# Second feed-forward block: a fixed interleave of the unit and quad streams, earlier weight prefetch and weight sums, a delay before hidden-tile transposes; softmax scaling on another engine

A Trainium2 kernel in Tile, reviewed for correctness before it was run.

## The reference

~~~python
import jax, jax.numpy as jnp
from jax import lax
import numpy as np
D_MODEL = 2048
BATCH = 1
SEQ = 256
DEPTH = 1
GRID_W = 64
CTX_LEN = 256
HEAD_DIM = 128
MIX_WIDTH = D_MODEL
ATT_HEADS = MIX_WIDTH // 2 // HEAD_DIM
KV_HEADS = ATT_HEADS // 4
GROUP = ATT_HEADS // KV_HEADS
M_HEADS = (MIX_WIDTH - ATT_HEADS * HEAD_DIM) // HEAD_DIM
ATT_Q_W = ATT_HEADS * HEAD_DIM
KV_W = KV_HEADS * HEAD_DIM
M_W = M_HEADS * HEAD_DIM
N_GATES = 4 * M_HEADS
PROJ_WIDTH = ATT_Q_W + 2 * KV_W + 4 * M_W + N_GATES
SPLIT_POINTS = (ATT_Q_W, ATT_Q_W + KV_W, ATT_Q_W + 2 * KV_W, ATT_Q_W + 2 * KV_W + 2 * M_W,
                ATT_Q_W + 2 * KV_W + 3 * M_W, ATT_Q_W + 2 * KV_W + 4 * M_W)
AXIS_DIM = HEAD_DIM // 2
ROPE_THETA = 10000.0
Q_BLOCK = 128
MLSTM_CHUNK = 64
CONV_K = 5
D_FF = 256 * ((8 * D_MODEL // 3 + 255) // 256)
N_MOD = 9
RMS_EPS = 1e-6
kernel_name = 'hybrid_gqa_mlstm_macaron_dit_layer'
def rms_norm(x, g):
    xf = x.astype(jnp.float32)
    y = xf * lax.rsqrt(jnp.mean(xf * xf, axis=-1, keepdims=True) + RMS_EPS)
    return (y * g.astype(jnp.float32)).astype(x.dtype)
def adaln(x, g, mod, i):
    return rms_norm(x, g) * (1 + mod[:, i + 1, None, :]) + mod[:, i, None, :]
def half_step_ffn(x, mod, i, g, w_up, w_down):
    h = adaln(x, g, mod, i)
    a, b = jnp.split(h @ w_up, 2, axis=-1)
    return x + 0.5 * mod[:, i + 2, None, :] * ((jax.nn.silu(a) * b) @ w_down)
def axial_rope_tables(rows):
    row = jnp.repeat(jnp.arange(rows), GRID_W).astype(jnp.float32)
    col = jnp.tile(jnp.arange(GRID_W), rows).astype(jnp.float32)
    inv = jnp.power(ROPE_THETA, -jnp.arange(0, AXIS_DIM, 2, dtype=jnp.float32) / AXIS_DIM)
    ang_r = row[:, None] * inv[None, :]
    ang_c = col[:, None] * inv[None, :]
    return (jnp.cos(ang_r), jnp.sin(ang_r), jnp.cos(ang_c), jnp.sin(ang_c))
def rotate_half(x, cos, sin):
    x1, x2 = jnp.split(x, 2, axis=-1)
    c, s = cos[:, None, :], sin[:, None, :]
    return jnp.concatenate([x1 * c - x2 * s, x2 * c + x1 * s], axis=-1)
def apply_axial_rope(x, rope):
    cr, sr, cc, sc = rope
    xr, xcol = jnp.split(x.astype(jnp.float32), 2, axis=-1)
    return jnp.concatenate([rotate_half(xr, cr, sr), rotate_half(xcol, cc, sc)], axis=-1).astype(x.dtype)
def short_conv(x, w, b):
    y = lax.conv_general_dilated(x, w[:, None, :].astype(x.dtype), window_strides=(1,),
                                 padding=[(CONV_K // 2, CONV_K // 2)],
                                 dimension_numbers=('NWC', 'WIO', 'NWC'),
                                 feature_group_count=x.shape[-1])
    return y + b
def mixer_projections(h, w_in, q_gain, k_gain, conv_w, conv_b, gate_b, rope):
    B, T, _ = h.shape
    aq, ak, av, mqk, mv, mo, gt = jnp.split(h @ w_in, SPLIT_POINTS, axis=-1)
    aq = rms_norm(aq.reshape(B, T, ATT_HEADS, HEAD_DIM), q_gain)
    ak = rms_norm(ak.reshape(B, T, KV_HEADS, HEAD_DIM), k_gain)
    if rope is not None:
        aq = apply_axial_rope(aq, rope)
        ak = apply_axial_rope(ak, rope)
    av = av.reshape(B, T, KV_HEADS, HEAD_DIM)
    mq, mk = jnp.split(jax.nn.silu(short_conv(mqk, conv_w, conv_b)), 2, axis=-1)
    mq = mq.reshape(B, T, M_HEADS, HEAD_DIM)
    mk = mk.reshape(B, T, M_HEADS, HEAD_DIM) * HEAD_DIM ** -0.5
    mv = mv.reshape(B, T, M_HEADS, HEAD_DIM)
    mo = jax.nn.sigmoid(mo)
    gt = (gt.astype(jnp.float32) + gate_b.astype(jnp.float32)).reshape(B, T, 4, M_HEADS)
    ig_f = gt[:, :, 0]
    lf_f = jax.nn.log_sigmoid(gt[:, :, 1])
    ig_b = gt[:, :, 2]
    lf_b = jax.nn.log_sigmoid(gt[:, :, 3])
    return (aq, ak, av), (mq, mk, mv, mo, ig_f, lf_f, ig_b, lf_b)
def attend(q, k, v):
    s = jnp.einsum('bqhgd,bkhd->bhgqk', q, k, preferred_element_type=jnp.float32) * HEAD_DIM ** -0.5
    p = jax.nn.softmax(s, axis=-1).astype(v.dtype)
    return jnp.einsum('bhgqk,bkhd->bqhgd', p, v)
def latent_attention(q, k_all, v_all):
    B, T = q.shape[:2]
    qb = q.reshape(B, T // Q_BLOCK, Q_BLOCK, KV_HEADS, GROUP, HEAD_DIM).swapaxes(0, 1)
    out = lax.map(lambda blk: attend(blk, k_all, v_all), qb)
    return out.swapaxes(0, 1).reshape(B, T, ATT_Q_W)
def mlstm_chunk(carry, inp):
    C0, n0, m0 = carry
    q, k, v, ig, lf = inp
    L = q.shape[2]
    b = jnp.cumsum(lf, axis=-1)
    lower = jnp.tril(jnp.ones((L, L), dtype=bool))
    d_log = jnp.where(lower, b[..., :, None] - b[..., None, :] + ig[..., None, :], -jnp.inf)
    inter = b + m0[..., None]
    m = jnp.maximum(inter, jnp.max(d_log, axis=-1))
    s = jnp.einsum('bhld,bhsd->bhls', q, k) * jnp.exp(d_log - m[..., None])
    a = jnp.exp(inter - m)
    num = jnp.einsum('bhls,bhsd->bhld', s, v) + a[..., None] * jnp.einsum('bhld,bhde->bhle', q, C0)
    den = jnp.abs(jnp.sum(s, axis=-1) + a * jnp.einsum('bhld,bhd->bhl', q, n0))
    h = num / jnp.maximum(den, jnp.exp(-m))[..., None]
    g = b[..., -1:] - b + ig
    total = b[..., -1] + m0
    m_new = jnp.maximum(total, jnp.max(g, axis=-1))
    wg = jnp.exp(g - m_new[..., None])
    decay = jnp.exp(total - m_new)
    C_new = decay[..., None, None] * C0 + jnp.einsum('bhs,bhsd,bhse->bhde', wg, k, v)
    n_new = decay[..., None] * n0 + jnp.einsum('bhs,bhsd->bhd', wg, k)
    return (C_new, n_new, m_new), h
def mlstm_scan(q, k, v, ig, lf, state):
    B, T, H, d = q.shape
    nc = T // MLSTM_CHUNK
    def chunks(a):
        a = a.astype(jnp.float32).reshape((B, nc, MLSTM_CHUNK) + a.shape[2:])
        return jnp.moveaxis(jnp.moveaxis(a, 3, 2), 1, 0)
    state, h = lax.scan(mlstm_chunk, state, (chunks(q), chunks(k), chunks(v), chunks(ig), chunks(lf)))
    h = jnp.moveaxis(jnp.moveaxis(h, 0, 1), 2, 3).reshape(B, T, H, d)
    return h, state
def mlstm_bidir(q, k, v, ig_f, lf_f, ig_b, lf_b, s_f, s_b):
    h_f, s_f = mlstm_scan(q, k, v, ig_f, lf_f, s_f)
    flip = lambda a: jnp.flip(a, axis=1)
    h_b, s_b = mlstm_scan(flip(q), flip(k), flip(v), flip(ig_b), flip(lf_b), s_b)
    return (h_f + flip(h_b)).astype(q.dtype), s_f, s_b
def mixer_output(att, hm, mo, m_gain, w_out):
    B, T = att.shape[:2]
    hm = rms_norm(hm, m_gain.reshape(M_HEADS, HEAD_DIM)) * mo.reshape(B, T, M_HEADS, HEAD_DIM)
    return jnp.concatenate([att.reshape(B, T, ATT_Q_W), hm.reshape(B, T, M_W)], axis=-1) @ w_out
def setup_inputs(seed: int = 0) -> dict:
    key = jax.random.key(seed)
    ks = jax.random.split(key, 20)
    D = D_MODEL
    nrm = lambda k, shape, scale: jax.random.normal(k, shape, jnp.float32) * scale
    f_bias = jnp.linspace(3.0, 6.0, M_HEADS, dtype=jnp.float32)
    gate_sel = jnp.array([0.0, 1.0, 0.0, 1.0], jnp.float32)
    gate_b = (nrm(ks[16], (DEPTH, 4, M_HEADS), 0.1)
              + gate_sel[None, :, None] * f_bias[None, None, :]).reshape(DEPTH, N_GATES)
    return {
        'x': nrm(ks[0], (BATCH, SEQ, D), 1.0),
        'c': nrm(ks[1], (BATCH, D), 1.0),
        'ctx': nrm(ks[2], (BATCH, CTX_LEN, D), 1.0),
        'c_ctx': nrm(ks[3], (D,), 1.0),
        'w_mod': nrm(ks[4], (DEPTH, D, N_MOD * D), 0.5 * D ** -0.5),
        'b_mod': nrm(ks[5], (DEPTH, N_MOD * D), 0.02),
        'g_norm': 1.0 + nrm(ks[6], (DEPTH, 3, D), 0.02),
        'w_ffn1_up': nrm(ks[7], (DEPTH, D, 2 * D_FF), D ** -0.5),
        'w_ffn1_down': nrm(ks[8], (DEPTH, D_FF, D), D_FF ** -0.5),
        'w_ffn2_up': nrm(ks[9], (DEPTH, D, 2 * D_FF), D ** -0.5),
        'w_ffn2_down': nrm(ks[10], (DEPTH, D_FF, D), D_FF ** -0.5),
        'w_in': nrm(ks[11], (DEPTH, D, PROJ_WIDTH), D ** -0.5),
        'q_gain': 1.0 + nrm(ks[12], (DEPTH, HEAD_DIM), 0.02),
        'k_gain': 1.0 + nrm(ks[13], (DEPTH, HEAD_DIM), 0.02),
        'conv_w': nrm(ks[14], (DEPTH, CONV_K, 2 * M_W), CONV_K ** -0.5),
        'conv_b': nrm(ks[15], (DEPTH, 2 * M_W), 0.02),
        'gate_b': gate_b,
        'm_gain': 1.0 + nrm(ks[17], (DEPTH, M_W), 0.02),
        'w_out': nrm(ks[18], (DEPTH, MIX_WIDTH, D), MIX_WIDTH ** -0.5),
        'g_final': 1.0 + nrm(ks[19], (D,), 0.02),
    }
def reference(x, c, ctx, c_ctx, w_mod, b_mod, g_norm, w_ffn1_up, w_ffn1_down, w_ffn2_up, w_ffn2_down,
              w_in, q_gain, k_gain, conv_w, conv_b, gate_b, m_gain, w_out, g_final):
    B, T, _ = x.shape
    ROWS = T // GRID_W
    rope = axial_rope_tables(ROWS)
    silu_c = jax.nn.silu(c)
    silu_cc = jax.nn.silu(c_ctx)[None, :]
    zero_state = (jnp.zeros((B, M_HEADS, HEAD_DIM, HEAD_DIM), jnp.float32),
                  jnp.zeros((B, M_HEADS, HEAD_DIM), jnp.float32),
                  jnp.zeros((B, M_HEADS), jnp.float32))
    xl, xc = x, ctx
    for l in range(DEPTH):
        mod_l = (silu_c @ w_mod[l] + b_mod[l]).reshape(B, N_MOD, D_MODEL)
        mod_c = (silu_cc @ w_mod[l] + b_mod[l]).reshape(1, N_MOD, D_MODEL)
        xl = half_step_ffn(xl, mod_l, 0, g_norm[l, 0], w_ffn1_up[l], w_ffn1_down[l])
        xc = half_step_ffn(xc, mod_c, 0, g_norm[l, 0], w_ffn1_up[l], w_ffn1_down[l])
        hl = adaln(xl, g_norm[l, 1], mod_l, 3)
        hc = adaln(xc, g_norm[l, 1], mod_c, 3)
        mix = (w_in[l], q_gain[l], k_gain[l], conv_w[l], conv_b[l], gate_b[l])
        (aq_l, ak_l, av_l), m_l = mixer_projections(hl, *mix, rope)
        (aq_c, ak_c, av_c), m_c = mixer_projections(hc, *mix, None)
        hm_c, st_f, st_b = mlstm_bidir(*m_c[:3], *m_c[4:], zero_state, zero_state)
        hm_l, _, _ = mlstm_bidir(*m_l[:3], *m_l[4:], st_f, st_b)
        att_l = latent_attention(aq_l, jnp.concatenate([ak_c, ak_l], axis=1),
                                 jnp.concatenate([av_c, av_l], axis=1))
        xl = xl + mod_l[:, 5, None, :] * mixer_output(att_l, hm_l, m_l[3], m_gain[l], w_out[l])
        xl = half_step_ffn(xl, mod_l, 6, g_norm[l, 2], w_ffn2_up[l], w_ffn2_down[l])
        if l + 1 < DEPTH:
            Bc, Tc = aq_c.shape[:2]
            att_c = attend(aq_c.reshape(Bc, Tc, KV_HEADS, GROUP, HEAD_DIM), ak_c, av_c)
            xc = xc + mod_c[:, 5, None, :] * mixer_output(att_c, hm_c, m_c[3], m_gain[l], w_out[l])
            xc = half_step_ffn(xc, mod_c, 6, g_norm[l, 2], w_ffn2_up[l], w_ffn2_down[l])
    return rms_norm(xl, g_final)
_drawn_inputs = setup_inputs
def setup_inputs(seed=0):
    import zlib
    import numpy as np
    out = dict(_drawn_inputs(seed))
    spreads = {}
    factors = {'b_mod': 3.204,
     'g_norm': 8.0,
     'q_gain': 8.0,
     'k_gain': 8.0,
     'conv_b': 64.0,
     'm_gain': 64.0,
     'g_final': 8.395,
     'conv_w': 4.446}
    for name, (base, spread) in spreads.items():
        noise = np.random.default_rng([zlib.crc32(name.encode()), seed]).standard_normal(out[name].shape)
        drawn = base * np.exp(spread * noise) if base else spread * noise
        out[name] = __import__('jax').numpy.asarray(drawn.astype(out[name].dtype))
    for name, factor in factors.items():
        out[name] = (out[name] * factor).astype(out[name].dtype)
    return out
~~~

## The kernel before

This version passed the check below.

Parts that the change does not touch are left out, as marked.

~~~python
from contextlib import ExitStack
import numpy as np
import concourse.bass as bass
import concourse.tile as tile
from concourse import mybir
from concourse._compat import with_exitstack
F32 = mybir.dt.float32
F32R = mybir.dt.float32r
BF16 = mybir.dt.bfloat16
FP8 = mybir.dt.float8e5
AF = mybir.ActivationFunctionType
ALU = mybir.AluOpType
AX = mybir.AxisListType
PSUM = bass.MemoryType.PSUM
DRAM = bass.MemoryType.DRAM
P = 128
D = 2048
KT = D // P
T = 256
HD = 128
NH = 8
NKV = 2
GRID_W = 64
D_FF = 256 * ((8 * D // 3 + 255) // 256)
NF = D_FF // P
NPRE = 3
WAIT = 3
N_IDLE = 4
N_HID = 3
PACE = (4, 2), (12, 13), (19, 19), (27, 28), (35, 37), (41, 44), (49, 51), (56, 54), (62, 61), (67, 70), (70, 76), (71, 85), (76, 96)
PACE += (83, 102), (87, 109), (91, 118), (94, 130), (97, 144), (101, 152), (107, 163), (110, 170), (128, 181)
BLOCKS2 = tuple((k, k + 4) for k in range(0, 16, 4))
BLOCKS = ((0, 1), (1, 2)) + tuple((k, k + 2) for k in range(2, 16, 2))
FB = 4
CB = 512
NCB = D // CB
EPS = 1e-6
ISQ = HD ** -0.5
CTX, LAT = 0, 1
PAIRS = (((0, 0), (0, 1), (1, 1)), ((0, 0), (1, 0), (1, 1)))
AQ0, AK0, AV0, MQ0, MK0, MV0, MO0, GT0 = 0, 1024, 1280, 1536, 2560, 3584, 4608, 5632
@with_exitstack
def tile_layer(ctx: ExitStack, tc: tile.TileContext, I: dict, out: bass.AP):
    nc = tc.nc
    pool = lambda **k: tc.tile_pool(**k)
# ... lines 46 to 50 left out
    dr = ctx.enter_context(pool(name="dr", bufs=1, space=DRAM))
    edge = ctx.enter_context(pool(name="edge", bufs=1, side="right"))
    edge.tile([P, 56], F32, name="edge")
    def bank():
        return ps["mm"].tile([P, 512], F32, tag="mm", name="mm")
    def tbank():
        return ps["tr"].tile([P, 512], F32, tag="tr", name="tr")
# ... lines 58 to 67 left out
    ident = cst.tile([P, P], F32, name="ident")
    ones = cst.tile([P, P], F32, name="ones")
    mhalf = cst.tile([P, 16], F32, name="mhalf")
# ... lines 71 to 76 left out
    vecs = cst.tile([P, 9 * KT + 3 * KT + 16 * 5 + 16], F32, name="vecs")
# ... lines 78 to 81 left out
    def raw_tile(n=2048):
        t = wp.tile([P, 2048], F32, tag="raw", name="raw", bufs=3)
        return t if n == 2048 else t[:, :n]
    def split(raw, n=2048):
        half = n // 2
        parts = []
        for h in range(2):
            hi = wp.tile([P, 1024], F32R, tag="hi", name="hi", bufs=4)[:, :half]
            lo = wp.tile([P, 1024], F32R, tag="lo", name="lo", bufs=4)[:, :half]
# ... lines 91 to 97 left out
        return at
    beside = {"load": iter(()), "part": iter(())}
    def load_split(src, n=2048):
        raw = raw_tile(n)
        nc.sync.dma_start(raw, src)
        wt = split(raw, n)
        next(beside["load"], None)
        return wt
    def mm3(out_ap, sh, sl, mh, ml, first, last, skip=False):
        tensor[0].matmul(out_ap, sh, mh, start=first, stop=False, skip_group_check=skip)
        tensor[0].matmul(out_ap, sh, ml, start=False, stop=False, skip_group_check=skip)
        tensor[0].matmul(out_ap, sl, mh, start=False, stop=last, skip_group_check=skip)
    def rsqrt_mean(ss, n, width=1):
        r = sm.tile([P, 16], F32, tag="rstd", name="rstd", bufs=4)[:, :width]
        nc.gpsimd.tensor_scalar(r, ss, 1.0 / n, EPS, op0=ALU.mult, op1=ALU.add)
        nc.gpsimd.tensor_tensor(r, r, mhalf[:, :width], op=ALU.pow)
        return r
    def sumsq(dst, x, n=512):
        junk = sm.tile([P, 512], BF16, tag="junk", name="junk", bufs=1)
        scalar[0].activation(junk[:, :n], x, AF.Square, accum_out=dst)
    def normalised(x, ss4, act=False):
        s1 = sm.tile([P, 1], F32, tag="s1", name="s1")
        nc.vector.tensor_reduce(s1, ss4, axis=AX.X, op=ALU.add)
        r = rsqrt_mean(s1, D)
        if act:
            nc.scalar.activation(x, x, AF.Copy, scale=r)
        else:
            nc.vector.tensor_scalar(x, x, r, None, op0=ALU.mult)
    def sumsq4(x):
        ss4 = sm.tile([P, 4], F32, tag="ss4", name="ss4", bufs=4)
# ... lines 128 to 133 left out
    sm.tile([P, 16], F32, name="smpad", bufs=1)
    cc = sm.tile([32, P], F32, tag="gr", name="cc")
    tc.keep_in_program_order(nc.sync.dma_start(cc, I["cc"]))
    nc.scalar.activation(cc, cc, AF.Silu)
    SC = cst.tile([P, 3, 2, KT], F32, name="SC")
    SH = cst.tile([P, 3, 2, KT], F32, name="SH")
    cst.tile([P, 48], F32, name="cstpad")
    mod_rows = {i: dr.tile([2, D], F32, name=f"mod{i}") for i in (2, 5, 8)}
    mT = cst.tile([P, 9, 2, KT, 2], F32, name="mT")
    ccd = dr.tile([2, D], F32, name="ccd")
# ... lines 144 to 155 left out
    def mod_items(items, load, raws, n_raws, cB, junk, pace, half=None):
# ... lines 157 to 168 left out
        for n, (i, kt, h) in enumerate(items):
            if cB.half(h) != half:
                half = cB.half(h)
                cB.load(half)
                waits += WAIT
            while done < np.interp(n, *zip((0, 0), *pace)) + waits:
                done += 1
                step()
# ... lines 177 to 190 left out
    class Beside:
        def __init__(self, sp, i0, i1, tiles, pace):
            self.cB = sp.tile([P, 1024], F32, name="cBl", bufs=1)
# ... lines 194 to 222 left out
        def close(self, limit):
            while self.n < limit or self.due:
                if self.n < limit and self.n in self.slots:
                    self.one()
                else:
                    self.finish(*self.due.pop(0)[1:])
        def steps(self):
            half = None
            while self.n < len(self.items) or self.due or self.late:
                while self.n < len(self.items):
                    h = self.items[self.n][2]
                    if h != half:
                        half = h
                        conditions({LAT: self.cB}, h, h + 1, (LAT,))
                        self.waits += WAIT
                    if self.n not in self.slots or self.done < np.interp(self.n, *zip((0, 0), *self.pace)) + self.waits:
                        break
                    self.one()
# ... lines 241 to 249 left out
    def mod_end(i, seqs):
        n, q = divmod(i, 3)
        cols = []
        for s in seqs:
            dst = (SH, SC)[q][:, n, s, :] if q < 2 else sm.tile([P, KT], F32, tag="gv", name="gv")
# ... lines 255 to 260 left out
    def mod_rows_out(i, s, v):
        pg = tbank()
        tc.keep_in_program_order(nc.tensor.transpose(pg[:KT, :P], v, ident))
        gr = sm.tile([KT, P], F32, tag="gr", name="gr")
        nc.vector.tensor_copy(gr, pg[:KT, :P])
        nc.sync.dma_start(mod_rows[i][s, :].rearrange("(k p) -> k p", p=P), gr)
    def gate_bc(gp, i, s, cb, bufs=2):
        g = gp.tile([P, CB], F32, tag="gate", name="gate", bufs=bufs)
# ... lines 269 to 280 left out
    def affine_split(src, n, pairs, hh, hl):
        h = scratch[-1].tile([P, 2, 256], F32, tag="h", name="h", bufs=2)
# ... lines 283 to 290 left out
        vector[0].tensor_tensor(hl, h, hh.bitcast(F32), op=ALU.subtract)
    def steps(it, n=1):
        for _ in range(n):
            next(it, None)
    def drain(it):
        for _ in it:
            pass
    def weave(main, side, every=1, skip=0):
        for n, _ in enumerate(main):
            if n >= skip and (n - skip) % every == every - 1:
# ... lines 301 to 336 left out
    x1d = dr.tile([T, D], F32, name="x1d")
    x2d = dr.tile([T, D], F32, name="x2d")
    hcm = pool(name="hp", bufs=1, side="right")
    hpool = hcm.__enter__()
    hhi = hpool.tile([P, KT, 512], F32R, tag="hh", name="hhi")
    hlo = hpool.tile([P, KT, 512], F32R, tag="hl", name="hlo")
    pre = [[bank(), bank()] for _ in range(NPRE)]
    with pool(name="st", bufs=1) as st:
        scratch.append(st)
        cP = st.tile([P, KT, 32], F32, name="cP")
# ... lines 347 to 352 left out
        cB = st.tile([P, 2, D], F32, name="cB")
        junk = st.tile([P, 1024], BF16, name="junkv")
        onesr = st.tile([32, P], F32R, name="onesr")
        vector[0].tensor_copy(onesr, ones[:32, :])
        cc2 = [st.tile([32, P], F32R, name=f"cc{x}") for x in "hl"]
        nc.scalar.activation(cc2[0], cc, AF.Copy)
        vector[0].tensor_tensor(cc2[1], cc, cc2[0].bitcast(F32), op=ALU.subtract)
        def diagonals(s):
            ms = []
            for x, tag in ((0, "hi"), (1, "lo")):
                for h in range(2):
                    m = wp.tile([P, 1024], F32R, tag=tag, name=tag, bufs=4)[:32]
# ... lines 365 to 379 left out
        def squares(s, t):
            ss4 = sm.tile([P, 4], F32, tag="ss4", name="ss4", bufs=4)
# ... lines 382 to 388 left out
        def factor(ss4):
            s1 = sm.tile([P, 1], F32, tag="s1", name="s1")
            vector[0].tensor_reduce(s1, ss4, axis=AX.X, op=ALU.add)
            r = sm.tile([P, 16], F32, tag="rstd", name="rstd", bufs=4)[:, :1]
# ... lines 393 to 417 left out
        def mod_unit():
            if ready:
                return ready.pop(0)
            raw = st.tile([P, 2048], F32, tag="mraw", name="mraw", bufs=4)
            tc.keep_in_program_order(nc.sync.dma_start(raw, I["w_m0"][next(unit)]))
            return raw
        def mod_sums(i, k0, k1, last=iter(())):
# ... lines 425 to 438 left out
            row = st.tile([P, 256], F32, tag="row", name="row", bufs=3)[:, :n]
# ... lines 440 to 457 left out
        for s in (CTX, LAT):
            for t in range(2):
                x = xs0[s, t] = st.tile([P, D], F32, name=f"xs{s}{t}")
# ... lines 461 to 487 left out
        h0 = st.tile([P, 2, 256], F32, tag="h", name="h", bufs=2)
# ... lines 489 to 539 left out
    hidd = [dr.tile([P, 4, FB, P], F32, name=f"hid{n}") for n in range(NF // FB)]
    NB = NF // FB
# ... lines 542 to 545 left out
    def form(tag, name):
        sp = ft if tag == "t" else fm
        return [sp.tile([P, 2, 8, P], F32R, tag=f"{tag}{x}", name=f"{name}{x}") for x in "hl"]
# ... lines 549 to 564 left out
    chain_ = [chp.tile([P, 2048], F32, name=f"chain{c}") for c in range(2)]
    accum = lambda dst, src: nc.gpsimd.dma_start(dst, src, accum_op=ALU.add)
    with pool(name="f1u", bufs=1) as f1u:
        junk8 = sm.tile([P, 512], BF16, tag="junk", name="junk8", bufs=1).bitcast(FP8)
        cBh = f1u.tile([P, 2, 1024], F32, name="cBh")
        def sraw():
            return f1u.tile([P, 1024], F32, tag="sraw", name="sraw", bufs=2)
        def ca_tile():
            return f1u.tile([P, CB], F32, tag="ca", name="ca", bufs=2)
        def tail(f, pab):
# ... lines 575 to 577 left out
            nc.sync.dma_start(hidd[0][:, :, f, :], sa.rearrange("p (t c) -> p t c", t=4))
        def part(n, ab, c):
            return I["w_up1b"][n - 1, ab, c]
        def first_chain(n, c):
# ... lines 582 to 642 left out
        def turned():
# ... lines 644 to 649 left out
            def staged():
                stg = chp.tile([P, CB], F32, tag="stg", name="stg")
# ... lines 652 to 659 left out
        def c12_tile():
            return f1u.tile([P, CB], F32, tag="c12", name="c12", bufs=2)
        def quad(n, after=lambda step: None):
            X, Y, Z = {}, {}, {}
            ca, cy, cb, ra = {}, {}, {}, {}
            def p1(s):
                ca[s] = ca_tile()
                nc.scalar.activation(ca[s], X[s], AF.Copy)
            def c11(s):
                add(ca[s], Z[s], ca[s])
                nc.scalar.activation(ca[s], ca[s], AF.Silu)
            def kept(s):
                cy[s] = f1u.tile([P, CB], F32, tag="cy", name="cy", bufs=2)
# ... lines 673 to 684 left out
            def c21(s):
# ... lines 686 to 688 left out
                turn.append((n, 2 * s + 1, ca[s]))
            def chained(ab, c):
                return lambda q: accum(chain_[q], part(n, ab, c + q))
            def again(q):
# ... lines 693 to 696 left out
            def loaded(q):
                ra[q] = raw_tile()
                nc.sync.dma_start(ra[q], part(n, 1, 2 + q))
                return ra[q]
            def plain(q):
                r = raw_tile()
                nc.sync.dma_start(r, part(n, 0, 2 + q))
# ... lines 704 to 769 left out
    acc = f1.tile([P, 4, D], F32, name="acc", bufs=1)
    ss1 = {}
    col = lambda t, cb: acc[:, t, cb * CB : (cb + 1) * CB]
    sums = [hpool.tile([P, 4, 2, 1024], F32R, tag=g, name=f"sums{g}") for g in ("hh", "hl")]
    place = {g: sums[q // 4][:, q % 4] for q, g in enumerate(("a11", "a12", "n1", "s4", "s2", "s3", "a22"))}
    def two(name):
        return f1.tile([P, 2, CB], F32, tag="two", name=name)
# ... lines 777 to 816 left out
    LAST = [(CTX, cb) for cb in (1, 3, 0, 2)] + [(LAT, cb) for cb in (2, 0, 3, 1)]
# ... lines 818 to 825 left out
    NP = (NB - 1) // 2
    def pair(p):
# ... lines 828 to 833 left out
        w = lambda m, cb: I["w_dn1"][2 * p + m, cb]
        def put(t, cb, b, first=False):
            if first and p == 0:
                nc.scalar.activation(col(t, cb), b, AF.Copy)
# ... lines 838 to 875 left out
        GATES = {0: 0, 1: 2, 4: 1, 5: 3, 11: 0, 12: 2}
# ... lines 877 to 925 left out
    hhi = hpool.tile([P, KT, 512], F32R, tag="hh", name="hhi")
    hlo = hpool.tile([P, KT, 512], F32R, tag="hl", name="hlo")
    def adaln(s):
        r = sm.tile([P, 16], F32, tag="rstd", name="rstd", bufs=4)[:, :2]
# ... lines 930 to 941 left out
    def last1():
        norm = iter(())
        kept = {}
        for s in (CTX, LAT):
            for i, (_, cb) in [(i, x) for i, x in enumerate(LAST) if x[0] == s]:
# ... lines 947 to 953 left out
                for t in range(2 * s, 2 * s + 2):
# ... lines 955 to 957 left out
                    y = chp.tile([P, CB], F32, tag="stg", name="y")
# ... lines 959 to 962 left out
                    if n == 0 and t == 2 * s:
                        ss1[s] = sm.tile([P, 16], F32, tag="rstd", name="ss8", bufs=4)[:, :8]
# ... lines 965 to 993 left out
    with ExitStack() as mx:
        m1cm = pool(name="m1", bufs=2)
        m1 = m1cm.__enter__()
        one = lambda shape, name, dt=F32, tag="": m1.tile(shape, dt, name=name, bufs=1, tag=tag or name)
# ... lines 998 to 1019 left out
        N_EARLY, N_MIXER = 62, 109
        early2 = one([P, 2, 1024], "early2", tag="mqT")
        tiles = [(mm.tile([P, 1024], F32, name="sr0"), 128)] + [(mm2.tile([P, 1024], F32, name=f"sr{j}"), N_MIXER) for j in (1, 2)]
# ... lines 1023 to 1037 left out
        negMd = dr.tile([NH, 2, T], F32, name="negMd")
        def gates():
# ... lines 1040 to 1069 left out
            MT = m1.tile([NH, 2, 2, P], F32, tag="A", name="MT")
            for d in range(2):
# ... lines 1072 to 1083 left out
                m3 = sm.tile([NH, 1], F32, tag="m3", name="m3")
# ... lines 1085 to 1088 left out
            negM = m1.tile([NH, 2, T], F32, tag="nM", name="negM")
# ... lines 1090 to 1117 left out
        def conv(b, ch, ns):
            y = m1.tile([P, 512], F32, tag="cy", name="cy", bufs=3)[:, : ns * T]
# ... lines 1120 to 1128 left out
        def state(h, kTc):
# ... lines 1130 to 1132 left out
            kn = m1.tile([P, 2, P], F32, tag="kn", name="kn", bufs=1)
            nc.scalar.activation(kn, tb[:, :256].rearrange("p (t d) -> p t d", t=2), AF.Copy)
            vw = m1.tile([P, 2, 2, 130], F32, tag="E", name="vw")
# ... lines 1136 to 1173 left out
        def latents():
            held = {}
            for h in range(NH + 1):
                if h < NH:
                    while ready[0] <= h:
                        yield
                    nM = m1.tile([P, 2, T], F32, tag="nM", name="nM")
# ... lines 1181 to 1186 left out
                    E = m1.tile([P, 2, 3, P], F32, tag="E", name="E")
                    A = m1.tile([P, 2, T], F32, tag="A", name="A")
# ... lines 1189 to 1213 left out
                if h:
                    E, A = held.pop(h - 1)
# ... lines 1216 to 1218 left out
        def heads_out(h, t, E, A):
# ... lines 1220 to 1227 left out
            den = sm.tile([P, 2], F32, tag="den", name="den", bufs=4)
# ... lines 1229 to 1235 left out
        for h in range(NH):
            b = bank()[:, :T]
            for n, _ in enumerate(channels("w_mq", h, T, b)):
                if (h, n) in ((0, 3), (1, 2)):
                    steps(st)
                if n % 2 and (h, n) not in ((1, 1), (1, 3)):
                    steps(lat)
            y = conv(b, h, 1)
            nc.scalar.activation(mqT[:, h, :], y, AF.Silu)
            ready[0] = h + 1
        rope = m1.tile([P, 2, 2, P], F32, tag="cy", name="rope", bufs=3)
# ... lines 1247 to 1262 left out
        def head_norm(b, nh, w, rt_t):
            b3 = b.rearrange("p (h d) -> p h d", d=HD)
            sq = m1.tile([P, 512], F32, tag="cy", name="sq", bufs=3)[:, : nh * HD]
            nc.scalar.activation(sq, b, AF.Square)
            ss = sm.tile([P, 4], F32, tag="hss", name="hss")[:, :nh]
            nc.vector.tensor_reduce(ss, sq.rearrange("p (h d) -> p h d", d=HD), axis=AX.X, op=ALU.add)
            r = rsqrt_mean(ss, HD, nh)
            y = sq
            y3 = y.rearrange("p (h d) -> p h d", d=HD)
            def factored():
                nc.vector.tensor_tensor(y3, y3, r.unsqueeze(2).to_broadcast([P, nh, HD]), op=ALU.mult)
                return y
            if rt_t is None:
                nc.vector.tensor_tensor(y3, b3, gains[:, w, :].unsqueeze(1).to_broadcast([P, nh, HD]), op=ALU.mult)
                return factored()
            xn = m1.tile([P, 512], F32, tag="cy", name="xn", bufs=3)[:, : nh * HD]
# ... lines 1279 to 1337 left out
        kv_steps = evacs(bkv, ev_kv)
        for n, _ in enumerate(project("w_q0", 512, (2, 3), bq[0])):
            steps(kv_steps if n % 2 else lat)
        drain(kv_steps)
        drain(lat)
        queries(1)
        k1 = one([P, 2, 2, T], "k1", F32R, tag="slot1")
# ... lines 1345 to 1351 left out
        def attention(kv):
            items = [(t, g) for t in range(2) for g in range(4)]
            pr, pT, o = {}, {}, {}
            for i in range(len(items) + 2):
                if i < len(items):
# ... lines 1357 to 1360 left out
                    nm = sm.tile([P, 1], F32, tag="nm", name="nm")
                    nc.vector.tensor_reduce(nm, b, axis=AX.X, op=ALU.max)
                    nc.vector.tensor_scalar(nm, nm, -ISQ, None, op0=ALU.mult)
                    p = m1.tile([P, 512], F32, tag="E", name="pr")
                    sd = sm.tile([P, 1], F32, tag="sd", name="sd")
                    nc.scalar.activation(p, b, AF.Exp, scale=ISQ, bias=nm, accum_out=sd)
                    nc.vector.reciprocal(sd, sd)
                    nc.scalar.activation(p, p, AF.Copy, scale=sd)
                    pr[i] = p
                if 0 <= i - 1 < len(items):
                    p = pr.pop(i - 1)
                    tb = tbank()
                    for k in range(4):
                        nc.tensor.transpose(tb[:, k * P : (k + 1) * P], p[:, k * P : (k + 1) * P], ident)
                    pT[i - 1] = m1.tile([P, 512], F32, tag="A", name="pT")
                    nc.scalar.activation(pT[i - 1], tb, AF.Copy)
                if 0 <= i - 2:
# ... lines 1378 to 1381 left out
                    for k in range(4):
                        nc.tensor.matmul(
                            o[t][:, g * P : (g + 1) * P],
                            av[:, k, kv * HD : (kv + 1) * HD],
                            p[:, k * P : (k + 1) * P],
                            start=g == 0 and k == 0,
                            stop=k == 3,
                            skip_group_check=True,
# ... lines 1390 to 1393 left out
        def mlstm_out(c):
            for t in range(2):
                xc = hm[:, t, c * 512 : (c + 1) * 512]
                x3 = xc.rearrange("p (h d) -> p h d", d=HD)
                sq = m1.tile([P, 512], F32, tag="cy", name="msq", bufs=3)
                nc.scalar.activation(sq, xc, AF.Square)
                ss = sm.tile([P, 4], F32, tag="hss", name="mss")
                nc.vector.tensor_reduce(ss, sq.rearrange("p (h d) -> p h d", d=HD), axis=AX.X, op=ALU.add)
                r = rsqrt_mean(ss, HD, 4)
                nc.vector.tensor_tensor(xc, xc, gm[:, t, c * 512 : (c + 1) * 512], op=ALU.mult)
                nc.vector.tensor_tensor(x3, x3, r.unsqueeze(2).to_broadcast([P, 4, HD]), op=ALU.mult)
                yield
        cxs = {}
        def mlstm_cat(c):
            for t in range(2):
# ... lines 1409 to 1412 left out
                cxs[c, t] = m1.tile([P, 512], F32, tag="nM", name="cx")
# ... lines 1414 to 1417 left out
        weave(project("w_o0", 512, (2, 3), bo[0]), q_steps, 4)
        drain(q_steps)
        att = [attention(0), attention(1)]
        o_steps = evacs(bo[0], lambda t, b: ev_o(0, t, b))
        for n, _ in enumerate(project("w_o1", 512, (2, 3), bo[1])):
            if n % 4 == 1:
                steps(o_steps)
            elif n % 3 == 2:
                steps(att[0])
        drain(o_steps)
        o_steps = evacs(bo[1], lambda t, b: ev_o(1, t, b))
        outs = [mlstm_out(0), mlstm_out(1)]
        cats = [mlstm_cat(0), mlstm_cat(1)]
        for n, _ in enumerate(project("w_q1", 512, (2, 3), bq[1])):
            if n in (1, 4):
                steps(o_steps)
            elif n % 3 == 2:
                steps(att[0])
            elif n in (6, 9):
                steps(outs[0])
            elif n in (10, 13):
                steps(cats[0])
            elif n in (12, 15):
                steps(outs[1])
        drain(o_steps)
        drain(outs[0])
        drain(cats[0])
        drain(outs[1])
        drain(att[0])
        mods.close(N_MIXER)
        mm2cm.__exit__(None, None, None)
        late2 = one([P, 2, 1024], "late2", tag="mkT")
        mods.more([(late2[:, 0, :], 128), (late2[:, 1, :], 128), (one([P, 1024], "late1", tag="C1"), 128)], nc.sync)
        hcm.__exit__(None, None, None)
        x2cm = pool(name="x2p", bufs=1, side="right")
        x2p = x2cm.__enter__()
        x2 = [x2p.tile([P, D], F32, name=f"x2{t}") for t in range(2)]
        xTcm = pool(name="xT", bufs=1, side="right")
        xTp = xTcm.__enter__()
        x2T = xTp.tile([P, KT, T], F32, name="x2T")
        rB = x2p.tile([P, T], F32, name="rB")
        for t in range(2):
            nc.sync.dma_start(x2[t], x1d[t * P : (t + 1) * P, :])
        m2p = mx.enter_context(pool(name="m2", bufs=2, side="right"))
        chi2 = m2p.tile([P, KT, T], F32R, name="cathi", bufs=1)
        clo2 = m2p.tile([P, KT, T], F32R, name="catlo", bufs=1)
# ... lines 1464 to 1467 left out
        ss2 = [sm.tile([P, 4], F32, tag="ss4", name="ss4", bufs=4) for _ in range(2)]
        def out_proj(cb, gs, bs):
            bs.extend(bank() for _ in range(2))
            for n, g in enumerate(gs):
                wt = load_split(I["w_out"][cb, g])
                for j in range(4):
                    k = 4 * g + j
                    w = slice(j * CB, (j + 1) * CB)
                    for t in range(2):
                        tt = slice(t * P, (t + 1) * P)
                        mm3(bs[t], chi2[:, k, tt], clo2[:, k, tt], *wt(w), n == 0 and j == 0, n == len(gs) - 1 and j == 3)
                    if j == 3:
                        next(beside["part"], None)
                    yield
        def residual(cb, bs):
            c = slice(cb * CB, (cb + 1) * CB)
            g5 = gate_bc(m2p, 5, LAT, cb, 1)
            for t in range(2):
                y = m2p.tile([P, CB], F32, tag="cx", name="yo")
# ... lines 1487 to 1512 left out
        h2hi = f2.tile([P, KT, T + 64], F32R, name="h2hi", bufs=1)[:, :, : T + 2]
        h2lo = f2.tile([P, KT, T + 64], F32R, name="h2lo", bufs=1)[:, :, : T + 2]
# ... lines 1515 to 1553 left out
        def factor():
            tb = tbank()
            for t in range(2):
                s1 = sm.tile([P, 1], F32, tag="s1", name="s1")
                nc.vector.tensor_reduce(s1, ss2[t], axis=AX.X, op=ALU.add)
                r = rsqrt_mean(s1, D)
                rr = m2p.tile([P, P], F32, tag="cx", name="rr")
# ... lines 1561 to 1563 left out
        for q in range(NCB):
            if q:
                prods = products(2, pre, 4 * q, 4 * q + 4, h2hi, h2lo)
                steps(prods)
            if not q:
                weave(prods, xT)
                drain(xT)
                factor()
            else:
                weave(prods, scaled(3) if q == 2 else iter(()))
            drain(h2(q))
    with f2x:
        def hid_tiles():
            return [f2.tile([P, FB, T], F32R, tag=g, name=g, bufs=N_HID) for g in ("hid2h", "hid2l")]
        def sab_tile():
            return f2.tile([P, CB], F32, tag="sab", name="sab")
# ... lines 1580 to 1583 left out
        def tail(pab, f, hids):
            sh = sm.tile([P, 2], F32, tag="den", name="shift", bufs=4)
# ... lines 1586 to 1616 left out
        f2b = f2x.enter_context(pool(name="f2b", bufs=2))
        f3 = ctx.enter_context(pool(name="f3", bufs=1, side="right"))
        acc2 = f2b.tile([P, 2, D], F32, name="acc2", bufs=1)
        chain_ = [f3.tile([P, 2048], F32, tag=f"c{q}", name=f"chain2{q}") for q in range(2)]
        LAST = NF // FB - 1
        QUADS = tuple(n for n in range(1, LAST) if n != 3)
        def part(n, ab, c):
            return I["w_up2b"][n - 1, ab, c]
        for q in range(2):
            nc.sync.dma_start(chain_[q], part(QUADS[0], 0, q))
        hv = [x.rearrange("p k (t c) -> p t k c", t=2) for x in (h2hi[:, :, :T], h2lo[:, :, :T])]
        quarter = lambda t, kh: [x[:, t, 8 * kh : 8 * kh + 8, :] for x in hv]
        a11, a12, a21, a22 = quarter(0, 0), quarter(0, 1), quarter(1, 0), quarter(1, 1)
        forms2 = {g: f3.tile([P, 2, 8, P], F32R, tag=f"f{i}", name=f"{g}f") for i, g in enumerate(("n1", "s4", "s2", "s3"))}
        n1, s4, s2, s3 = ([x[:, 0], x[:, 1]] for x in (forms2[g] for g in ("n1", "s4", "s2", "s3")))
        def ra_tile():
            return f2b.tile([P, 2048], F32, tag="ra", name="ra")
        def token_forms():
# ... lines 1635 to 1653 left out
            yield
            negative_less(v, a11)
            put(s2, v)
            yield
            negative_less(v, a12)
            put(s4, v)
            yield
            v = ra_tile()[:, :1024].rearrange("p (k c) -> p k c", k=8)
            difference(v, a11, a21)
            put(s3, v)
            yield
        turn = []
        summed = set()
        def turned():
            if not turn:
                return
            n, t, sa, sign = turn[0]
            if n not in hids:
                if n - 1 not in hids or len(hids) - len(summed) >= N_HID:
                    return
                hids[n] = hid_tiles()
            turn.pop(0)
            tb = tbank()
            for j in range(FB):
                nc.tensor.transpose(tb[:, j * P : (j + 1) * P], sa[:, j * P : (j + 1) * P], ident)
            t3 = tb.rearrange("p (j c) -> p j c", j=FB)
            hh, hl = (x[:, :, t * P : (t + 1) * P] for x in hids[n])
            nc.scalar.activation(hh, t3, AF.Copy, scale=sign)
            if sign < 0:
                nc.vector.scalar_tensor_tensor(hl, t3, -1.0, hh.bitcast(F32), op0=ALU.mult, op1=ALU.subtract)
            else:
                nc.vector.tensor_tensor(hl, t3, hh.bitcast(F32), op=ALU.subtract)
            done.add((n, t))
        done = set()
        def wait_turn(n, t, sa, sign):
            turn.append((n, t, sa, sign))
            turn.sort(key=lambda x: x[:2])
        def ca_tile():
            return f2b.tile([P, CB], F32, tag="ca", name="ca", bufs=3)
        def quad(n):
            add = lambda o, x, y: nc.vector.tensor_tensor(o, x, y, op=ALU.add)
            mul = lambda o, x, y: nc.vector.tensor_tensor(o, x, y, op=ALU.mult)
            B, ra, g = {}, {}, {}
            def p1():
                g["a"] = ca_tile()
                nc.scalar.activation(g["a"], B["X"], AF.Copy)
            def c11():
                add(g["a"], B["Y"], g["a"])
                nc.scalar.activation(g["a"], g["a"], AF.Silu)
            def kept():
                g["y"] = f2b.tile([P, CB], F32, tag="cy", name="cy", bufs=1)
# ... lines 1705 to 1716 left out
            def c21():
# ... lines 1718 to 1720 left out
                wait_turn(n, 1, g["a"], -1.0)
            def chained(ab, c):
                return lambda q: accum(chain_[q], part(n, ab, c + q))
            def again(q):
                if n != QUADS[-1]:
                    nc.sync.dma_start(chain_[q], part(QUADS[QUADS.index(n) + 1], 0, q))
            def plain(q):
                r = raw_tile()
                nc.sync.dma_start(r, part(n, 0, 2 + q))
                return r
            def ahead(q):
                ra[q] = ra_tile()
                nc.sync.dma_start(ra[q], part(n, 1, 2 + q))
            def summed_half(q, h):
                w = slice(h * 1024, (h + 1) * 1024)
                add(chain_[q][:, w], chain_[q][:, w], ra[q][:, w])
                if h:
                    accum(ra[q], part(n, 1, q))
            between = {(2, 1): (0, 0), (3, 0): (0, 1), (3, 1): (1, 0), (4, 0): (1, 1)}
            held = lambda q: chain_[q]
            order = (
                (a11, held, "X", True, chained(1, 0), p1),
                (a12, plain, "Y", True, ahead, c11),
                (n1, held, "Y", True, None, kept),
                (s4, lambda q: ra[q], "Y", False, None, p35),
                (s2, held, "X", False, chained(0, 2), c12),
                (s3, lambda q: ra[q], "X", False, None, c22),
                (a22, held, "Y", True, again, c21),
            )
            for m, (a, src, dst, fresh, then, use) in enumerate(order):
                for q in range(2):
                    if q == 0 and fresh:
                        B[dst] = psx.tile([P, 512], F32, tag=dst, name=dst)
                    wt = split(src(q))
                    if then:
                        then(q)
                    if (m, q) in between:
                        summed_half(*between[m, q])
                    for j in range(4):
                        k = 4 * q + j
                        mm3(B[dst], a[0][:, k, :], a[1][:, k, :], *wt(slice(j * CB, (j + 1) * CB)), fresh and k == 0, k == 7, True)
                    if q:
                        use()
                    yield
        def up(n):
            sab = []
            for ab in range(2):
                bs = [bank() for _ in range(2)]
                for u in range(4):
                    wt = load_split(part(n, ab, u))
                    for j in range(4):
                        k = 4 * u + j
# ... lines 1773 to 1784 left out
                    yield
        def block(b, n, wt, t, first=True, last=True):
            tt = slice(t * P, (t + 1) * P)
            for j in range(FB):
                w = slice(j * CB, (j + 1) * CB)
                mm3(b, hids[n][0][:, j, tt], hids[n][1][:, j, tt], *wt(w), first and j == 0, last and j == FB - 1)
            return b
        late = {}
        def down(*ns):
            for cb in range(NCB):
                c = slice(cb * CB, (cb + 1) * CB)
                bs = [bank() for _ in range(2)]
                for n in ns:
                    assert (n, 1) in done or not n
                    wt = load_split(I["w_dn2"][n, cb])
                    for t in range(2):
                        block(bs[t], n, wt, t, n == ns[0], n == ns[-1])
                    if n == ns[-1]:
                        for t in range(2):
# ... lines 1804 to 1808 left out
                            if n == LAST - 1:
                                half_gated(a, a, late["g8"][:, c])
                                accum(a, x2d[t * P : (t + 1) * P, c])
                        if cb == NCB - 1:
                            summed.update(ns)
                    yield
        def units():
            yield from up(3)
            for n in (0, 2, 4):
                yield from down(n, n + 1)
            yield from up(LAST)
            yield from down(6, 7)
        N_UNITS, N_FIRST = 2 * 8 + 4 * 8, 2
        def before_final():
            late["g8"] = f3.tile([P, D], F32, tag="c0", name="g8")
            late["gf"] = f3.tile([P, D], F32, tag="c1", name="gf")
            nc.sync.dma_start(late["g8"], mod_rows[8][LAT, :].partition_broadcast(P))
            nc.sync.dma_start(late["gf"], I["g_final"].partition_broadcast(P))
        def quads():
            for n in QUADS:
                yield from quad(n)
        forms = token_forms()
        side, n_side, n_quads = quads(), 0, 14 * len(QUADS)
        for u, _ in enumerate(units()):
            steps(forms)
            turned()
            while n_side < n_quads * (u + 1 - N_FIRST) / (N_UNITS - N_FIRST):
                next(side)
                n_side += 1
                turned()
        assert u == N_UNITS - 1 and n_side == n_quads
        drain(side)
        while turn:
            turned()
        before_final()
        drain(down(LAST - 2, LAST - 1))
        def last2():
            parts = []
            for cb in range(NCB):
                if cb >= 2:
# ... lines 1849 to 1852 left out
                hi = f3.tile([P, 2048], F32R, tag=f"f{2 * cb}", name=f"hi{cb}")
                lo = f3.tile([P, 2048], F32R, tag=f"f{2 * cb + 1}", name=f"lo{cb}")
# ... lines 1855 to 1860 left out
            def ended(t, ss):
                s1 = sm.tile([P, 1], F32, tag="s1", name="s1")
                pin(nc.vector.tensor_reduce(s1, ss, axis=AX.X, op=ALU.add))
                r = sm.tile([P, 16], F32, tag="rstd", name="rstd", bufs=4)[:, :1]
                pin(nc.vector.tensor_scalar(r, s1, 1.0 / D, EPS, op0=ALU.mult, op1=ALU.add))
                nc.gpsimd.tensor_tensor(r, r, mhalf[:, :1], op=ALU.pow)
                for cb in (0, 2, 1, 3):
                    c = slice(cb * CB, (cb + 1) * CB)
                    a = acc2[:, t, c]
                    if t and cb == 3:
                        pin(nc.vector.scalar_tensor_tensor(a, a, r, late["gf"][:, c], op0=ALU.mult, op1=ALU.mult))
                    elif cb >= 2:
                        pin(nc.vector.tensor_scalar(a, a, r, None, op0=ALU.mult))
                    else:
                        nc.scalar.activation(a, a, AF.Copy, scale=r)
                    nc.sync.dma_start(out[t * P : (t + 1) * P, c], a)
                    if not t and not cb:
                        yield
            sss = [sm.tile([P, 4], F32, tag="ss4", name="ss4", bufs=4) for _ in range(2)]
            first = ended(0, sss[0])
            for t in range(2):
                for cb in range(NCB):
# ... lines 1883 to 1888 left out
                    sumsq(sss[t][:, cb : cb + 1], a)
                    if cb or t:
                        gain(*divmod(4 * t + cb - 1, 4))
                    if t:
                        steps(first)
            drain(ended(1, sss[1]))
        last2()
def _rope_tables():
# ... lines 1897 to 1899 left out
    col = np.tile(np.arange(GRID_W), rows).astype(np.float32)
# ... lines 1901 to 1904 left out
def _laid_out(a):
    asc = np.ascontiguousarray
    part = lambda v: v.reshape(-1, P).T
    m = {
        "x": asc(a["x"][0]),
# ... lines 1910 to 1919 left out
    cw = a["conv_w"][0].T.reshape(16, P, 5).transpose(1, 0, 2).reshape(P, 80)
    m["vecs"] = asc(np.concatenate([part(a["b_mod"][0]), part(a["g_norm"][0]), cw, part(a["conv_b"][0])], 1))
    wm = a["w_mod"][0].reshape(D, 9, D)
    def units(i, a_, b):
        n = (b - a_) * P
        k = 2048 // n
        return wm[:, i, a_ * P : b * P].reshape(KT // k, k, P, n).transpose(0, 2, 1, 3).reshape(KT // k, P, 2048)
    def block(k0, k1):
        still = [wm[:, 0, k0 * P : (k0 + 1) * P].T[None]] if k1 - k0 == 2 else []
        return still + [units(0, k1 - 1, k1), units(1, k0, k1)]
    m["w_m0"] = asc(np.concatenate([u for b in BLOCKS for u in block(*b)]))
    m["w_mt"] = asc(wm[:, 2:].reshape(D, 7, KT, P).transpose(1, 2, 3, 0))
    for n in "12":
# ... lines 1933 to 1936 left out
        m[f"w_up{n}b"] = asc(rest.transpose(4, 3, 0, 2, 1, 5).reshape(nf // FB - 1, 2, 4, P, 2048))
        first = up[:, :, :, :FB].transpose(3, 2, 1, 0, 4).reshape(-1, 2, P, 2048)
        m[f"w_up{n}"] = asc(first[NPRE:])
        pre = first[:NPRE].reshape(2 * NPRE, P, KT, P)
        loads = []
        for k0, k1 in BLOCKS if n == "1" else BLOCKS2:
# ... lines 1943 to 1962 left out
def kernel(**inputs):
    import concourse.bacc as _bacc
    from concourse.bass_utils import run_bass_kernel_spmd as _run
    nc = _bacc.Bacc("TRN2", target_bir_lowering=False, num_devices=1, dynamic_dma_scratch_size=1024)
    arrays = {f"in_{k}": v for k, v in _laid_out({k: np.asarray(v) for k, v in inputs.items()}).items()}
    I = {k[3:]: nc.dram_tensor(k, v.shape, mybir.dt.from_np(v.dtype), kind="ExternalInput").ap() for k, v in arrays.items()}
    out = nc.dram_tensor("out_0", (T, D), F32, kind="ExternalOutput").ap()
# ... lines 1970 to 1974 left out
~~~

## The change

The second FFN replaces its proportional pacing with an explicit `sequence()` that interleaves ordinary units with the steps of the seven-product quads. The second weight buffer `ra` is now loaded during the first product, so the vector additions into the held weight chain can begin earlier in each quad. A hidden tile is transposed only `N_TURN` steps after it was queued, which gives its elementwise work time to finish. In attention, the scaling of the probabilities moves from ScalarE to VectorE to balance the two engines.

~~~diff
--- before.py
+++ after.py
@@ -26,8 +26,9 @@
 NPRE = 3
 WAIT = 3
 N_IDLE = 4
 N_HID = 3
+N_TURN = 2
 PACE = (4, 2), (12, 13), (19, 19), (27, 28), (35, 37), (41, 44), (49, 51), (56, 54), (62, 61), (67, 70), (70, 76), (71, 85), (76, 96)
 PACE += (83, 102), (87, 109), (91, 118), (94, 130), (97, 144), (101, 152), (107, 163), (110, 170), (128, 181)
 BLOCKS2 = tuple((k, k + 4) for k in range(0, 16, 4))
 BLOCKS = ((0, 1), (1, 2)) + tuple((k, k + 2) for k in range(2, 16, 2))
@@ -1364,9 +1365,9 @@
                     p = m1.tile([P, 512], F32, tag="E", name="pr")
                     sd = sm.tile([P, 1], F32, tag="sd", name="sd")
                     nc.scalar.activation(p, b, AF.Exp, scale=ISQ, bias=nm, accum_out=sd)
                     nc.vector.reciprocal(sd, sd)
-                    nc.scalar.activation(p, p, AF.Copy, scale=sd)
+                    nc.vector.tensor_scalar(p, p, sd, None, op0=ALU.mult)
                     pr[i] = p
                 if 0 <= i - 1 < len(items):
                     p = pr.pop(i - 1)
                     tb = tbank()
@@ -1663,12 +1664,15 @@
             put(s3, v)
             yield
         turn = []
         summed = set()
+        born, clock = {}, [0]
         def turned():
             if not turn:
                 return
             n, t, sa, sign = turn[0]
+            if clock[0] < born[n, t] + N_TURN:
+                return
             if n not in hids:
                 if n - 1 not in hids or len(hids) - len(summed) >= N_HID:
                     return
                 hids[n] = hid_tiles()
@@ -1686,8 +1690,9 @@
             done.add((n, t))
         done = set()
         def wait_turn(n, t, sa, sign):
             turn.append((n, t, sa, sign))
+            born[n, t] = clock[0]
             turn.sort(key=lambda x: x[:2])
         def ca_tile():
             return f2b.tile([P, CB], F32, tag="ca", name="ca", bufs=3)
         def quad(n):
@@ -1730,18 +1735,21 @@
                 return r
             def ahead(q):
                 ra[q] = ra_tile()
                 nc.sync.dma_start(ra[q], part(n, 1, 2 + q))
+            def first(q):
+                accum(chain_[q], part(n, 1, q))
+                ahead(q)
             def summed_half(q, h):
                 w = slice(h * 1024, (h + 1) * 1024)
                 add(chain_[q][:, w], chain_[q][:, w], ra[q][:, w])
                 if h:
                     accum(ra[q], part(n, 1, q))
-            between = {(2, 1): (0, 0), (3, 0): (0, 1), (3, 1): (1, 0), (4, 0): (1, 1)}
+            between = {(2, 0): (0, 0), (2, 1): (0, 1), (3, 1): (1, 0), (4, 0): (1, 1)}
             held = lambda q: chain_[q]
             order = (
-                (a11, held, "X", True, chained(1, 0), p1),
-                (a12, plain, "Y", True, ahead, c11),
+                (a11, held, "X", True, first, p1),
+                (a12, plain, "Y", True, None, c11),
                 (n1, held, "Y", True, None, kept),
                 (s4, lambda q: ra[q], "Y", False, None, p35),
                 (s2, held, "X", False, chained(0, 2), c12),
                 (s3, lambda q: ra[q], "X", False, None, c22),
@@ -1817,9 +1825,16 @@
             for n in (0, 2, 4):
                 yield from down(n, n + 1)
             yield from up(LAST)
             yield from down(6, 7)
-        N_UNITS, N_FIRST = 2 * 8 + 4 * 8, 2
+        def sequence():
+            yield from "uu"
+            for n in range(len(QUADS)):
+                yield from "ss"
+                for m in range(1, 7):
+                    yield from "ss"
+                    if m != 3 or n % 4 != 3:
+                        yield "u"
         def before_final():
             late["g8"] = f3.tile([P, D], F32, tag="c0", name="g8")
             late["gf"] = f3.tile([P, D], F32, tag="c1", name="gf")
             nc.sync.dma_start(late["g8"], mod_rows[8][LAT, :].partition_broadcast(P))
@@ -1827,19 +1842,19 @@
         def quads():
             for n in QUADS:
                 yield from quad(n)
         forms = token_forms()
-        side, n_side, n_quads = quads(), 0, 14 * len(QUADS)
-        for u, _ in enumerate(units()):
-            steps(forms)
+        streams = {"u": units(), "s": quads()}
+        for x in sequence():
+            next(streams[x])
+            if x == "u":
+                steps(forms)
+            clock[0] += 1
             turned()
-            while n_side < n_quads * (u + 1 - N_FIRST) / (N_UNITS - N_FIRST):
-                next(side)
-                n_side += 1
-                turned()
-        assert u == N_UNITS - 1 and n_side == n_quads
-        drain(side)
+        for x in streams.values():
+            assert next(x, x) is x
         while turn:
+            clock[0] += 1
             turned()
         before_final()
         drain(down(LAST - 2, LAST - 1))
         def last2():
~~~

## The check

The check is the build for the chip, then a run in the instruction-level simulator with its race detector on. The run must end, and the outputs must be finite and agree with the reference within bounds. The ways it can end:

A. it passes
B. a data race: two accesses to the same memory (SBUF, PSUM or DRAM) that nothing orders, a PSUM bank conflict among them
C. a semaphore race: a wait that different increments can meet, or an increment or clear that is not ordered with a wait and can change what the wait sees
D. deadlock or hang: instructions wait on each other for ever, whether the build finds the cycle, the simulator stops, or the run times out
E. NaN or inf turns up in an output or on the way
F. wrong values: finite, but they differ from the reference by more than the check allows
G. a read of memory that was never written or still holds another tile's data, or an access out of bounds
H. the build refuses the kernel: no space, an operand or instruction that the hardware rules do not allow, or a check of the builder such as low-precision accumulation
I. the chip stops the program with an error

## The review, before the run

**Stream counts.** `QUADS` is 1, 2, 4, 5, 6, 7, 8, 9, so there are 8 quads of 14 steps, or 112. `sequence()` yields 8·14 = 112 "s" and 2 + 8·6 − 2 = 48 "u". `units()` has two `up` and four `down` of 8 yields each, also 48. The closing `next(x, x) is x` holds.

**Delayed turns.** Block 1's `c21` is queued at clock 20 and turned at clock 22, right after u7. `down(0, 1)` first needs `(1, 1)` at u9. Block 3 waits for `summed` at u15. Its two halves turn after u15 and after the next step, before u17 asserts `(3, 1)`. Block 5's second half turns after u24, before u25. The final `while turn` advances the clock, so it ends. These asserts hold.

**Slots of `ra` (two).** `ahead` now runs at product 0, between steps of `token_forms`. The first form's `v` frees its slot after `put(s4, v)`. The later `v` for `s3` may wait until `ra[0]` is split at product 5. That split needs only `hi`/`lo` slots, and nothing before it needs `s3`, so no cycle appears.

**Form order.** Three form steps precede `n1`, four precede `s4`, five precede `s2` and six precede `s3`. That suffices unless the omitted lines hold two or more yields.

**Slots of `ca` (three).** Block 9's turns wait for u47, and the last quad's next `ca` may wait on them. Product 6 writes a fresh Y bank and does not appear to need that tile, so u47 can still run.

**Softmax scaling.** `nc.vector.tensor_scalar(p, p, sd, None, op0=ALU.mult)` has the same operands and meaning as the ScalarE copy, and both are ordered by tile dependencies.

**Weight sums, the least trusted place.** Write A_c = `part(n, 0, c)` and B_c = `part(n, 1, c)`.
- The chain starts as A_q. After `first(q)` it is A_q + B_q, and `ra[q]` is B_{2+q}.
- Product 2 (`n1`) needs A_q + B_q.
- Product 3 (`s4`) needs the plain B_{2+q}.
- Product 4 (`s2`) needs A_q + B_q + B_{2+q}.
- Product 5 (`s3`) needs B_{2+q} + B_q.

`summed_half(q, h)` does more than add into the chain. On `h == 1` it also issues `accum(ra[q], part(n, 1, q))`, which turns `ra[q]` into the `s3` operand. It must therefore come after `s4` has split `ra[q]`.

The old table ran half (0, 1) at (3, 0). The loop calls `wt = split(src(q))` first, so `ra[0]` had already been copied into `hi`/`lo` when the accumulate was issued.

The new table runs (0, 1) at (2, 1):
- (2, 0): split `chain_[0]`, then add the lower half of `ra[0]` into it. This is sound.
- (2, 1): split `chain_[1]`, add the upper half of `ra[0]` into `chain_[0]`, then accumulate B_0 into `ra[0]`.
- (3, 0): `s4` splits `ra[0]`, which is now B_2 + B_0.
- (3, 1): `s4` splits `ra[1]`, which is still B_3, because half (1, 1) stays at (4, 0).

Tile orders the split after the accumulating DMA because the code issues them that way. There is no race and no unwritten read, only a wrong operand. Products 4 and 5 still receive the right sums.

**Size of the error.** The Y sum gains `s4`[k = 0..3]·B_0. `s4` combines four quarters of the input, so its variance is about 4σ². Over 512 of 2048 rows with weight variance 1/2048, the extra term has variance about σ². The correct second-half column block also has variance about σ². The gated hidden values of the first 128 tokens are thus wrong by about their own size in 8 of 11 blocks, and the final RMS norm does not remove that. Every value stays finite.

Chances: A 2%, B 1%, C 1%, D 4%, E 1%, F 86%, G 3%, H 2%, I 0%.
Forecast: F

## The result

The version gave wrong values.

~~~text
output 0 (1, 256, 2048): relative error 3.007e-01 (under 2e-2 is asked for); farthest at (0, 2, 1230): -44.169715881347656 for -4.407740116119385
~~~

## Why

The fault is the new trip for one entry of `between`. The old table had `(3, 0): (0, 1)`. The new one has `(2, 1): (0, 1)`.

The call `summed_half(0, 1)` does two things. It adds the upper half of `ra[0]` into `chain_[0]`. Because `h` is 1, it then issues `accum(ra[q], part(n, 1, q))`, which changes `ra[0]` itself.

Let A_c be `part(n, 0, c)` and B_c be `part(n, 1, c)`. `ahead(0)` loads B_2 into `ra[0]`. Product 3, `(s4, lambda q: ra[q], "Y", False, None, p35)`, wants it unchanged. Product 5, `s3`, wants B_2 + B_0.

Each trip of the quad runs `wt = split(src(q))` first, then `then(q)`, then the `between` entry.

- Before the change, trip (3, 0) split `ra[0]` into `hi` and `lo` and only then issued the accumulate. `s4` got B_2 and `s3` later got B_2 + B_0.
- After the change, trip (2, 1) adds the upper half and accumulates B_0. Trip (3, 0) then splits B_2 + B_0 for `s4`.
- For q = 1 nothing is wrong. `ra[1]` is split at (3, 1), and its accumulate stays at (4, 0).

The chain is also right, because both halves of B_2 are added into `chain_[0]` before `ra[0]` changes. So `s2` and `s3` get their proper operands. Only `s4` in k = 0..3 is multiplied by B_2 + B_0 in place of B_2.

The dependency tracking keeps the order in which the code issues these accesses. The sequence is therefore well ordered, written and finite, which fits a report of wrong values and of nothing else.

The product goes into the Y bank after `n1`, to be used by `p35`. In the seven-product scheme that the forms suggest, that product enters only the second-half (`ab` = 1, not the Silu gate) columns of the first 128 tokens. The farthest element, at token 2, agrees with this, although the bodies of `p35` and `c12` are left out. The extra term has about the variance of the correct value, in the 8 blocks of `QUADS`. That is ample for a relative error of 3.007e-01 against a bound of 2e-2.

No repair is shown. The smallest one is to put that entry back (not run):

`between = {(2, 0): (0, 0), (3, 0): (0, 1), (3, 1): (1, 0), (4, 0): (1, 1)}`

At (3, 0) the split of `ra[0]` again precedes the accumulate. The upper half still reaches `chain_[0]` before `s2` splits it at (4, 0). Keeping the addition at (2, 1) and moving only the accumulate to (3, 0) would do the same (not run). Either one restores the operand, so it would be a cure and not a silenced check.

The other edits do not account for the error. `first(q)` issues the same accumulate into `chain_[q]` as `chained(1, 0)` did, and loads `ra[q]` earlier. `sequence()`, `N_TURN` and `born` change when work is issued and not its operands. The probability scaling on VectorE has the same operands as before.

The evidence is one relative error and one element. It does not show that this entry makes up all of the error, nor that the rest of the change would pass once it is repaired.

## On a chip

The chip would give wrong values too: the code issues the accumulate into `ra[0]` before the split that reads it for `s4`, and the waits enforce exactly that order. This rests on the code alone; no run on a chip is shown.

## The review in hindsight

The review named the fault and the letter. The deciding step was to see that "`summed_half(q, h)` does more than add into the chain" and then to write down what `ra[0]` holds at each trip beside what each product needs. With the order of `split(src(q))` and the `between` call inside the loop, this showed that (2, 1) comes before the split at (3, 0), while the old (3, 0) came after it.

Its remark that this is "no race and no unwritten read, only a wrong operand" was the right reason for F over B or G. Its estimate put the damage in the first 128 tokens, and the farthest element is at token 2.

## What to carry to other kernels

When a step moves earlier in a software pipeline, list every buffer it writes, in-place accumulates at its end included, and find the last reader of the old contents. Automatic dependency tracking keeps the order in which the code issues conflicting accesses to a tile, so a read placed after the overwrite raises no race and gives finite wrong numbers. Write the symbolic contents of each reused buffer per trip beside what each consumer needs. Check the order inside a trip too, since here the old slot was safe only because `split` runs before the `between` call.
